# A change to a kernel

A Trainium2 kernel in Tile for eight cores. Each change is traced through the code before it is run; then its result is given, and at the end why.

## The inputs

From the reference program:

~~~python
D_MODEL = 1024
BATCH = 1
SEQ = 512
DEPTH = 1
LRU_WIDTH = 512
LRU_BLOCKS = 8
LRU_BLOCK_DIM = LRU_WIDTH // LRU_BLOCKS
LRU_CONV = 4
LRU_C = 8.0
N_HEADS = 8
HEAD_DIM = 64
ATT_WIDTH = N_HEADS * HEAD_DIM
MIX_WIDTH = LRU_WIDTH + ATT_WIDTH
IN_WIDTH = 2 * LRU_WIDTH + 3 * ATT_WIDTH
MOBA_BLOCK = 256
MOBA_TOPK = 3
Q_CHUNK = 32
D_FF = 3072
FFN_CONV = 3
PLE_DIM = 256
EPS = 1e-6
NEG = -1e30
kernel_name = "hymba_rglru_moba_convffn_ple"
_drawn_inputs = setup_float32
def setup_float32(seed: int = 0) -> dict:
    key = jax.random.key(0)
    ks = jax.random.split(key, 24)
    f32 = jnp.float32
    def nrm(k, shape, scale):
        return jax.random.normal(k, shape, f32) * scale
    def gain(k, shape):
        return 1.0 + 0.05 * jax.random.normal(k, shape, f32)
    u = jax.random.uniform(ks[9], (DEPTH, LRU_WIDTH), f32, 0.9, 0.999)
    a0 = u ** (1.0 / LRU_C)
    lru_lambda = jnp.log(a0) - jnp.log1p(-a0)
    return {
        "x": nrm(ks[0], (BATCH, SEQ, D_MODEL), 1.0),
        "p": nrm(ks[1], (DEPTH, BATCH, SEQ, PLE_DIM), 1.0),
        "ln_mix": gain(ks[2], (DEPTH, D_MODEL)),
        "w_in": nrm(ks[3], (DEPTH, D_MODEL, IN_WIDTH), D_MODEL ** -0.5),
        "conv_w": nrm(ks[4], (DEPTH, LRU_CONV, LRU_WIDTH), LRU_CONV ** -0.5),
        "conv_b": nrm(ks[5], (DEPTH, LRU_WIDTH), 0.01),
        "gate_a_w": nrm(ks[6], (DEPTH, LRU_BLOCKS, LRU_BLOCK_DIM, LRU_BLOCK_DIM), LRU_BLOCK_DIM ** -0.5),
        "gate_a_b": nrm(ks[7], (DEPTH, LRU_WIDTH), 0.01),
        "gate_x_w": nrm(ks[8], (DEPTH, LRU_BLOCKS, LRU_BLOCK_DIM, LRU_BLOCK_DIM), LRU_BLOCK_DIM ** -0.5),
        "gate_x_b": nrm(ks[10], (DEPTH, LRU_WIDTH), 0.01),
        "lru_lambda": lru_lambda,
        "q_gain": gain(ks[11], (DEPTH, HEAD_DIM)),
        "k_gain": gain(ks[12], (DEPTH, HEAD_DIM)),
        "w_out": nrm(ks[13], (DEPTH, MIX_WIDTH, D_MODEL), MIX_WIDTH ** -0.5),
        "ln_ffn": gain(ks[14], (DEPTH, D_MODEL)),
        "w_up": nrm(ks[15], (DEPTH, D_MODEL, 2 * D_FF), D_MODEL ** -0.5),
        "ffn_conv_w": nrm(ks[16], (DEPTH, FFN_CONV, D_FF), FFN_CONV ** -0.5),
        "ffn_conv_b": nrm(ks[17], (DEPTH, D_FF), 0.01),
        "w_down": nrm(ks[18], (DEPTH, D_FF, D_MODEL), D_FF ** -0.5),
        "ln_ple": gain(ks[19], (DEPTH, D_MODEL)),
        "w_ple_gate": nrm(ks[20], (DEPTH, D_MODEL, D_MODEL), D_MODEL ** -0.5),
        "w_ple_proj": nrm(ks[21], (DEPTH, PLE_DIM, D_MODEL), PLE_DIM ** -0.5),
    }
def setup_float32(seed=0):
    import zlib
    import numpy as np
    out = dict(_drawn_inputs(seed))
    spreads = {}
    factors = {'gate_a_b': 64.0,
     'gate_x_b': 60.922,
     'q_gain': 6.474,
     'k_gain': 7.162,
     'ffn_conv_b': 8.0,
     'ln_ple': 7.356,
     'conv_b': 2.798}
    for name, (base, spread) in spreads.items():
        noise = np.random.default_rng([zlib.crc32(name.encode()), seed]).standard_normal(out[name].shape)
        drawn = base * np.exp(spread * noise) if base else spread * noise
        out[name] = __import__('jax').numpy.asarray(drawn.astype(out[name].dtype))
    for name, factor in factors.items():
        out[name] = (out[name] * factor).astype(out[name].dtype)
    return out
def setup_inputs():
    return {k: jnp.asarray(v).astype(jnp.bfloat16) for k, v in setup_float32(0).items()}
~~~

## The kernel

This version passes the check below.

~~~python
import numpy as np
from concourse import mybir
import concourse.bass as bass
from concourse.libnrt import PhysicalAddress
from concourse.replica_groups import get_dma_mask_from_physical, logical_to_physical_core_id
A = mybir.ActivationFunctionType
O = mybir.AluOpType
BF = mybir.dt.bfloat16
HF = mybir.dt.float16
F32 = mybir.dt.float32
AX = mybir.AxisListType
ET = mybir.EngineType
ALL = ("core_a", "core_b", "hbm")
GROUPS = [list(range(8))]
EPS = 1e-6
NEG = -1e30
def input_shard_spec():
    return {
        "p": (None, None, ALL, None),
        "conv_w": (None, None, ALL),
        "conv_b": (None, ALL),
        "gate_a_w": (None, ALL, None, None),
        "gate_a_b": (None, ALL),
        "gate_x_w": (None, ALL, None, None),
        "gate_x_b": (None, ALL),
        "lru_lambda": (None, ALL),
        "ffn_conv_w": (None, None, ALL),
        "ffn_conv_b": (None, ALL),
        "w_down": (None, ALL, None),
    }
def kernel(tc, ins, outs):
    nc = tc.nc
    pid = nc.sync.partition_id()
    pida = nc.gpsimd.partition_id()
    with tc.sbuf_pool(name="sb", bufs=1) as sb, tc.psum_pool(name="ps", bufs=1) as pp:
        with tc.manual_schedule(engines={ET.PE, ET.Activation, ET.DVE, ET.Pool, ET.SP}):
            body(tc, ins, outs, sb, pp, pid, pida)
def body(tc, ins, outs, sb, pp, pid, pida):
    nc = tc.nc
    V, S, G, T, SP = nc.vector, nc.scalar, nc.gpsimd, nc.tensor, nc.sync
    out = outs[0]
    sync = mybir.DependencyInfo(mybir.DependencyClass.Sync, mybir.DependencyReason.SCHED_ONLY)
    def st(shape, dt, name, **kw):
        return sb.tile(shape, dt, name=name, **kw)
    def wk(name, dt=F32):
        return pp.tile([128, 512 if dt == F32 else 1024], dt, name=name, tag="wk", bufs=7)
    def after(ins_, dep):
        tc.add_manual_dep(ins_.ins, dep.ins.name, sync, reason="pace")
    x = ins["x"][0]
    xT = st([128, 8, 512], BF, "xT")
    wi = st([128, 8, 5, 64], BF, "wi")
    wsrc = ins["w_in"][0].rearrange("(k p) (g n) -> p k g n", p=128, g=5)
    for h in (0, 1):
        SP.dma_start_transpose(out=xT[:, 4 * h:4 * h + 4, :], in_=x[:, h * 512:(h + 1) * 512])
    grow = st([8, 128], BF, "grow")
    prow = st([28, 128], BF, "prow")
    pr = st([64, 140], BF, "pr")
    S.preload_act_table_set("natural_log_exp_and_others")
    ident = st([128, 128], BF, "ident")
    G.dma_start(out=grow[:], in_=ins["ln_mix"][0].rearrange("(k p) -> k p", p=128))
    G.memset(ident[:], 0.0)
    G.affine_select(out=ident[:], in_=ident[:], compare_op=O.not_equal, fill=1.0, base=0,
                    pattern=[[-1, 128]], channel_multiplier=1)
    for k in range(4):
        G.dma_start(out=wi[:, k, 0:4, :], in_=wsrc[:, k, 0:4, bass.ds(pida * 64, 64)])
    S.dma_start(out=pr[:, 134:138], in_=ins["conv_w"][0].rearrange("j c -> c j"))
    S.dma_start(out=pr[:, 0:64], in_=ins["gate_a_w"][0, 0])
    S.dma_start(out=pr[:, 64:128], in_=ins["gate_x_w"][0, 0])
    for e, c, name in ((S, 131, "lru_lambda"), (S, 130, "conv_b"), (G, 128, "gate_a_b"), (G, 129, "gate_x_b"),
                       (G, 132, "q_gain"), (G, 133, "k_gain")):
        e.dma_start(out=pr[:, c:c + 1], in_=ins[name][0].unsqueeze(1))
    for k in range(4, 8):
        SP.dma_start(out=wi[:, k, 0:4, :], in_=wsrc[:, k, 0:4, bass.ds(pid * 64, 64)])
    SP.dma_start(out=wi[:, :, 4, :], in_=wsrc[:, :, 4, bass.ds(pid * 64, 64)])
    one1 = st([128, 1], BF, "one1")
    V.memset(one1[:], 1.0 / 128)
    zt = st([128, 512], BF, "zt")
    V.memset(zt[:], 0.0)
    mhalf = st([128, 1], F32, "mhalf")
    V.memset(mhalf[:], -0.5)
    blk = st([128, 128], BF, "blk")
    V.memset(blk[:], 0.0)
    V.memset(blk[0:64, 0:64], 1.0 / 64)
    V.memset(blk[64:128, 64:128], 1.0 / 64)
    onesd = st([128, 128], BF, "onesd")
    V.memset(onesd[:], 1.0 / 1024)
    onesb = st([128, 128], BF, "onesb")
    V.memset(onesb[:], 1.0)
    epst = st([128, 1], F32, "epst")
    V.memset(epst[:], EPS)
    tiny = st([128, 1], F32, "tiny")
    V.memset(tiny[:], 1e-18)
    lnhalf = st([128, 1], F32, "lnhalf")
    V.memset(lnhalf[:], float(0.5 * np.log(0.5)))
    gwr = st([128, 128], BF, "gwr")
    gwi = st([128, 128], BF, "gwi")
    V.memset(gwr[:], 0.0)
    V.memset(gwi[:], 0.0)
    dz = st([64, 4, 192], BF, "dz")
    V.memset(dz[:], 0.0)
    xl = st([64, 515], HF, "xl")
    V.memset(xl[:, 0:3], 0.0)
    qa = st([65, 512], HF, "qa")
    ka = st([65, 512], HF, "ka")
    V.memset(qa[64:65, :], 1.0)
    identh = st([128, 128], HF, "identh")
    V.tensor_copy(identh[:], ident[:])
    onesh = st([128, 128], HF, "onesh")
    V.memset(onesh[:], 1.0)
    vv = st([128, 4, 128], HF, "vv")
    G.memset(vv[:], 1.0)
    ii2 = st([64, 128], BF, "ii2")
    V.tensor_copy(ii2[:, 0:64], ident[0:64, 0:64])
    V.tensor_copy(ii2[:, 64:128], ident[0:64, 0:64])
    sl = 2.0 ** -np.arange(1, 9, dtype=np.float64)
    tab = (sl[:, None] * (np.arange(512)[None, :] - 256)).astype(np.float16)
    tabd = nc.inline_tensor(tab, name="alibi")
    SP.dma_start(out=ka[64:65, :], in_=tabd[bass.ds(pid, 1), :])
    wo = st([128, 8, 1024], BF, "wo")
    wou = ins["w_out"][0].rearrange("(h r p) n -> h p r n", h=2, p=64)
    for r in (0, 1):
        for h in (0, 1):
            SP.dma_start(out=wo[64 * h:64 * h + 64, 4 * r:4 * r + 4, :], in_=wou[h, :, 4 * r:4 * r + 4, :])
    xo = st([64, 1024], BF, "xo")
    SP.dma_start(out=xo[:], in_=x[bass.ds(pid * 64, 64), :])
    po_ = st([64, 256], BF, "po_")
    SP.dma_start(out=po_[:], in_=ins["p"][0, 0])
    SP.dma_start(out=prow[0:8], in_=ins["ln_ffn"][0].rearrange("(k p) -> k p", p=128))
    SP.dma_start(out=prow[8:16], in_=ins["ln_ple"][0].rearrange("(k p) -> k p", p=128))
    SP.dma_start(out=prow[16:25], in_=ins["ffn_conv_w"][0].rearrange("j (k p) -> (j k) p", p=128))
    SP.dma_start(out=prow[25:28], in_=ins["ffn_conv_b"][0].rearrange("(k p) -> k p", p=128))
    wu = st([128, 8, 2, 384], BF, "wu")
    wus = ins["w_up"][0].rearrange("(k p) (g n) -> p k g n", p=128, g=2)
    SP.dma_start(out=wu[:, :, 0, :], in_=wus[:, :, 0, bass.ds(pid * 384, 384)])
    def loadu(h):
        return SP.dma_start(out=wu[:, 4 * h:4 * h + 4, 1, :], in_=wus[:, 4 * h:4 * h + 4, 1, bass.ds(pid * 384, 384)])
    loadu(0)
    loadu(1)
    jt = pp.tile([128, 512], F32, name="jt", tag="jt", bufs=1)
    def warm(n):
        for _ in range(n):
            T.matmul(jt[:], zt[:, 0:128], zt[:], start=True, stop=True)
    rsx = st([128, 4], F32, "rsx")
    sqx = st([128, 8, 512], BF, "sqx")
    sqp = st([128, 5, 512], BF, "sqp")
    xg = st([128, 8, 512], HF, "xg")
    plg, pqk, pmx, pd = wk("plg"), wk("pqk"), wk("pmx"), wk("pd")
    gmix = st([128, 8], F32, "gmix")
    lx = st([128, 512], F32, "lx")
    rb = st([128, 512], F32, "rb")
    rbh = st([128, 512], BF, "rbh")
    rbl = st([128, 512], BF, "rbl")
    ex = st([128, 512], BF, "ex")
    warm(8)
    gp = wk("gp", BF)
    T.transpose(gp[:, 0:8], grow[:], ident[0:8, 0:8])
    V.tensor_copy(gmix[:], gp[:, 0:8])
    warm(2)
    def gainx(k):
        V.tensor_scalar(xg[:, k, :], xT[:, k, :], gmix[:, k:k + 1], None, op0=O.mult)
    def squarex(k):
        if k % 4 == 3:
            V.tensor_tensor(sqx[:, k, :], xT[:, k, :], xT[:, k, :], op=O.mult)
        else:
            S.square(sqx[:, k, :], xT[:, k, :])
    def proj(k):
        for dst, g in ((pqk, 2), (plg, 0)):
            T.matmul(dst[:], wi[:, k, g:g + 2, :].rearrange("p g n -> p (g n)"), xg[:, k, :],
                     start=(k == 0), stop=(k == 7))
    def pair(o, a, b):
        V.tensor_tensor(sqp[:, o, :], a, b, op=O.add)
    squarex(3)
    for k in range(4):
        gainx(k)
    for k in range(3):
        squarex(k)
    pair(0, sqx[:, 0, :], sqx[:, 1, :])
    pair(1, sqx[:, 2, :], sqx[:, 3, :])
    warm(5)
    proj(0)
    proj(1)
    proj(2)
    proj(3)
    T.matmul(pd[:, 0:138], ii2[:], pr[:, 0:138], start=True, stop=True)
    for k in range(4, 7):
        squarex(k)
    par = st([128, 10], F32, "par")
    S.copy(par[:], pd[:, 128:138])
    for h in (0, 64):
        S.copy(gwr[h:h + 64, h:h + 64], pd[h:h + 64, 0:64])
        S.copy(gwi[h:h + 64, h:h + 64], pd[h:h + 64, 64:128])
    for j in range(4):
        G.tensor_scalar(dz[:, j, 64:128], ident[0:64, 0:64], par[0:64, 6 + j:7 + j], None, op0=O.mult)
    squarex(7)
    pair(2, sqp[:, 0, :], sqp[:, 1, :])
    for k in range(4, 8):
        gainx(k)
    pair(3, sqx[:, 4, :], sqx[:, 5, :])
    pair(4, sqx[:, 6, :], sqx[:, 7, :])
    t0 = st([128, 4], F32, "t0")
    S.activation(t0[:, 0:1], par[:, 3:4], A.Abs)
    S.activation(t0[:, 1:2], t0[:, 0:1], A.Exp, scale=-1.0)
    S.activation(t0[:, 2:3], t0[:, 1:2], A.Ln, bias=1.0)
    A1 = st([128, 1], F32, "A1")
    nA1 = st([128, 1], F32, "nA1")
    G.tensor_scalar(t0[:, 3:4], par[:, 3:4], -1.0, 0.0, op0=O.mult, op1=O.max)
    G.tensor_tensor(A1[:], t0[:, 2:3], t0[:, 3:4], op=O.add)
    G.tensor_scalar(nA1[:], A1[:], 4.0, None, op0=O.mult)
    G.tensor_scalar(A1[:], A1[:], -4.0, None, op0=O.mult)
    gb2 = st([128, 2], F32, "gb2")
    G.tensor_scalar(gb2[:], par[:, 0:2], 0.5, None, op0=O.mult)
    gq = st([128, 1], F32, "gq")
    G.tensor_scalar(gq[0:64], par[0:64, 4:5], 0.125, None, op0=O.mult)
    proj(4)
    proj(5)
    for o in (2, 3, 4):
        T.matmul(pmx[:], onesd[:], sqp[:, o, :], start=(o == 2), stop=(o == 4))
    S.activation(lx[:], pmx[:], A.Ln, bias=epst[:])
    S.activation(rb[:], lx[:], A.Exp, scale=-0.5)
    V.tensor_scalar(ex[:], pmx[:], EPS, EPS * EPS, op0=O.mult, op1=O.add)
    G.tensor_copy(rbh[:], rb[:])
    G.tensor_tensor(rbl[:], rb[:], rbh[:], op=O.subtract)
    for k in range(6, 8):
        proj(k)
    sq = st([128, 512], BF, "sq")
    S.square(sq[:], pqk[:])
    pms = wk("pms")
    T.matmul(pms[:], ident[:], ex[:], start=True, stop=False)
    T.matmul(pms[:], blk[:], sq[:], start=False, stop=True)
    V.tensor_tensor(xl[:, 3:515], plg[0:64, :], rb[0:64, :], op=O.mult)
    gs = st([128, 256], F32, "gs")
    V.tensor_tensor(gs[0:64, :], plg[64:128, 0:256], rb[64:128, 0:256], op=O.mult)
    V.tensor_tensor(gs[64:128, :], plg[64:128, 256:512], rb[64:128, 256:512], op=O.mult)
    cmask = st([128, 128], BF, "cmask")
    G.memset(cmask[:], 0.0)
    G.affine_select(out=cmask[:], in_=cmask[:], compare_op=O.is_ge, fill=NEG, base=0,
                    pattern=[[-1, 128]], channel_multiplier=1)
    y = st([128, 512], BF, "y")
    ya = st([128, 8, 64], BF, "ya")
    wd = st([128, 3, 1024], BF, "wd")
    wds = ins["w_down"][0].rearrange("(j p) n -> p j n", p=128)
    wg = st([128, 8, 1024], BF, "wg")
    wgs = ins["w_ple_gate"][0].rearrange("(k p) n -> p k n", p=128)
    wp = st([128, 2, 1024], BF, "wp")
    chunks = [(wg[:, 2 * h:2 * h + 2, :], wgs[:, 2 * h:2 * h + 2, :]) for h in range(4)]
    chunks.insert(2, (wd[:], wds))
    chunks.insert(3, (wp[:], ins["w_ple_proj"][0].rearrange("(k p) n -> p k n", p=128)))
    chunks = chunks[::-1]
    def load(n, dep=None):
        for _ in range(n):
            if chunks:
                o, i = chunks.pop()
                d = SP.dma_start(out=o, in_=i)
                if dep is not None:
                    after(d, dep)
    with tc.collective(replica_groups=GROUPS, shared_outs=[ya[:]], sems=1) as cc:
        (r1,) = cc.sems
        rq = st([128, 512], F32, "rq")
        S.activation(rq[:], pms[:], A.Ln)
        S.activation(rq[:], rq[:], A.Exp, scale=-0.5)
        S.preload_act_table_set("gelu_apprx_tanh_and_others")
        pxc = wk("pxc")
        for j in range(4):
            for h in (0, 1):
                T.matmul(pxc[:, 0:256], dz[:, j, 64 - 64 * h:192 - 64 * h], xl[:, 256 * h + j:256 * h + j + 256],
                         start=(j == 0 and h == 0), stop=(j == 3 and h == 1))
        xc = st([128, 256], BF, "xc")
        V.tensor_scalar(xc[:], pxc[:, 0:256], par[:, 2:3], None, op0=O.add)
        V.scalar_tensor_tensor(qa[0:64, :], pqk[0:64, :], gq[0:64], rq[0:64, :], op0=O.mult, op1=O.mult)
        V.scalar_tensor_tensor(ka[0:64, :], pqk[64:128, :], par[64:128, 5:6], rq[64:128, :], op0=O.mult, op1=O.mult)
        nm = st([128, 4], F32, "nm")
        dgm = st([128, 4, 128], HF, "dgm")
        sc, P = {}, {}
        def score(i):
            n = (i + 1) * 128
            sc[i] = wk("sc")
            T.matmul(sc[i][:, 0:n], qa[0:65, i * 128:(i + 1) * 128], ka[0:65, 0:n], start=True, stop=False)
            T.matmul(sc[i][:, n - 128:n], ident[:], cmask[:], start=False, stop=True)
        def rowmax(i):
            n = (i + 1) * 128
            V.tensor_reduce(nm[:, i:i + 1], sc[i][:, 0:n], axis=AX.X, op=O.max, negate=True)
            V.tensor_scalar(dgm[:, i, :], ident[:], nm[:, i:i + 1], None, op0=O.mult)
        def scoret(j):
            n = (4 - j) * 128
            sc[4 + j] = wk("sct")
            T.matmul(sc[4 + j][:, 0:n], ka[0:65, j * 128:(j + 1) * 128], qa[0:65, j * 128:512], start=True, stop=False)
            T.matmul(sc[4 + j][:, 0:128], cmask[:], ident[:], start=False, stop=False)
            T.matmul(sc[4 + j][:, 0:n], onesh[:], dgm[:, j:4, :].rearrange("p i t -> p (i t)"), start=False, stop=True)
        def expo(j):
            n = (4 - j) * 128
            P[j] = st([128, 512], HF, f"P{j}")
            S.activation(P[j][:, 0:n], sc[4 + j][:, 0:n], A.Exp)
        def pvmul(j):
            T.matmul(po[:, j * 128:512], vv[:, j, :], P[j][:, 0:512 - j * 128], start=False, stop=(j == 0))
        thr = st([128, 256], F32, "thr")
        thi = st([128, 256], F32, "thi")
        tn = st([128, 256], F32, "tn")
        gl = st([128, 256], F32, "gl")
        lt = st([128, 2, 256], F32, "lt")
        zz = st([128, 256], F32, "zz")
        mu = st([128, 256], F32, "mu")
        aa = st([128, 256], F32, "aa")
        ix = st([128, 256], F32, "ix")
        hh = st([128, 256], F32, "hh")
        hl = st([128, 1], F32, "hl")
        rv = st([64, 512], F32, "rv")
        pv, prs = wk("pv"), wk("prs")
        pz = wk("pz")
        def pvproj(i):
            c = slice(i * 128, i * 128 + 128)
            for k in range(8):
                T.matmul(pv[:, i * 64:(i + 1) * 64], xg[:, k, c], wi[:, k, 4, :], start=(k == 0), stop=(k == 7))
        pvproj(0)
        pvproj(1)
        T.matmul(pz[:, 0:256], gwr[:], xc[:], start=True, stop=True)
        T.matmul(pz[:, 256:512], gwi[:], xc[:], start=True, stop=True)
        pvproj(2)
        pvproj(3)
        for i in range(4):
            c = slice(i * 128, i * 128 + 128)
            T.matmul(prs[:, i:i + 1], rbh[:, c], one1[:], start=True, stop=False)
            T.matmul(prs[:, i:i + 1], rbl[:, c], one1[:], start=False, stop=True)
        score(3)
        score(2)
        score(1)
        score(0)
        warm(4)
        rowmax(3)
        rowmax(2)
        S.activation(thr[:], pz[:, 0:256], A.Tanh, bias=gb2[:, 0:1], scale=0.5)
        S.activation(thi[:], pz[:, 256:512], A.Tanh, bias=gb2[:, 1:2], scale=0.5)
        S.activation(tn[:], thr[:], A.Tanh, bias=nA1[:], scale=nA1[:])
        S.activation(gl[:], gs[:], A.Gelu_apprx_tanh)
        S.preload_act_table_set("natural_log_exp_and_others")
        rowmax(1)
        rowmax(0)
        V.tensor_copy(rsx[:], prs[:, 0:4])
        V.tensor_tensor(vv[:, :, 0:64], pv[:, 0:256].rearrange("p (i n) -> p i n", i=4),
                        rsx[:].unsqueeze(2).to_broadcast([128, 4, 64]), op=O.mult)
        V.scalar_tensor_tensor(ix[:], thi[:], 1.0, xc[:], op0=O.add, op1=O.mult)
        xoT = st([128, 8, 64], BF, "xoT")
        pc = st([128, 28], F32, "pc")
        pcp = wk("pcp", BF)
        T.transpose(pcp[:, 0:28], prow[:], ident[0:28, 0:28])
        V.tensor_copy(pc[:], pcp[:, 0:28])
        gffn, gple = pc[:, 0:8], pc[:, 8:16]
        tpo = wk("tpo", BF)
        for k in range(8):
            T.transpose(tpo[:, k * 64:(k + 1) * 64], xo[:, k * 128:(k + 1) * 128], ident[0:64, 0:64])
        V.tensor_copy(xoT[:].rearrange("p k t -> p (k t)"), tpo[:, 0:512])
        ptp = wk("ptp", BF)
        for k in range(2):
            T.transpose(ptp[:, k * 64:(k + 1) * 64], po_[:, k * 128:(k + 1) * 128], ident[0:64, 0:64])
        pT = st([128, 2, 64], BF, "pT")
        V.tensor_copy(pT[:].rearrange("p k t -> p (k t)"), ptp[:, 0:128])
        po = wk("po")
        for j in (3, 2, 1, 0):
            scoret(j)
            warm(2 if j > 1 else 0)
        T.matmul(po[:], zt[:, 0:128], zt[:], start=True, stop=False)
        S.activation(lt[:, 0, :], tn[:], A.Ln, bias=tiny[:])
        expo(3)
        S.activation(lt[:, 1, :], tn[:], A.Ln, bias=1.0)
        V.tensor_tensor(zz[:], lt[:, 0, :], lt[:, 1, :], op=O.subtract)
        expo(2)
        S.activation(aa[:], thr[:], A.Exp, bias=A1[:], scale=A1[:])
        expo(1)
        S.activation(mu[:], zz[:], A.Exp, scale=0.5, bias=lnhalf[:])
        expo(0)
        V.tensor_tensor(mu[:], mu[:], ix[:], op=O.mult)
        V.tensor_scalar(mu[0:64, 0:1], ix[0:64, 0:1], 0.5, None, op0=O.mult)
        for j in (3, 2, 1, 0):
            pvmul(j)
        warm(7)
        for h in (0, 256):
            S.activation(rv[:, h:h + 256], po[64:128, h:h + 256], A.Ln)
        for h in (0, 256):
            S.activation(rv[:, h:h + 256], rv[:, h:h + 256], A.Exp, scale=-1.0)
        V.tensor_tensor_scan(hh[0:64, :], aa[0:64, :], mu[0:64, :], 0.0, op0=O.mult, op1=O.add)
        V.tensor_copy(hl[64:128], hh[0:64, 255:256])
        G.tensor_tensor(y[0:64, 0:256], hh[0:64, :], gl[0:64, :], op=O.mult)
        V.tensor_tensor_scan(hh[64:128, :], aa[64:128, :], mu[64:128, :], hl[64:128], op0=O.mult, op1=O.add)
        G.tensor_tensor(y[0:64, 256:512], hh[64:128, :], gl[64:128, :], op=O.mult)
        for h in (0, 256):
            V.tensor_tensor(y[64:128, h:h + 256], po[0:64, h:h + 256], rv[:, h:h + 256], op=O.mult)
        n = cc.remote_dma_broadcast_einops(ya[:], y[:].rearrange("p (s f) -> p s f", s=8), remote_sem=r1,
                                           rearrange="R p S f -> S p R f")
        cc.wait_inc(r1, n, acquire=[ya[:]])
    ua = [st([128, 8, 128], BF, f"ua{q}") for q in range(4)]
    ra = st([128, 8, 64], F32, "ra")
    h1 = st([128, 8, 64], F32, "h1")
    def fc(tap, j):
        return pc[:, 16 + 3 * tap + j:17 + 3 * tap + j]
    sqh = st([128, 8, 64], BF, "sqh")
    def sumsq(h, hsrc, pm):
        for mm in range(4 * h, 4 * h + 4):
            T.matmul(pm[:, 0:64], onesd[:], sqh[:, mm, :], start=(mm == 0), stop=(mm == 7))
    def rstd(name, pm):
        rs = st([128, 64], F32, name)
        S.activation(rs[:], pm[:, 0:64], A.Ln, bias=epst[:])
        S.activation(rs[:], rs[:], A.Exp, scale=-0.5)
        return rs
    uav = [u[:].rearrange("p r (k t) -> p r k t", k=2) for u in ua]
    def up(dst, g, j, qs=(0, 1, 2, 3)):
        for q in qs:
            for k in (0, 1):
                T.matmul(dst[:], wu[:, 2 * q + k, g, j * 128:(j + 1) * 128], uav[q][:, :, k, :],
                         start=(q == 0 and k == 0), stop=(q == 3 and k == 1))
    with tc.collective(replica_groups=GROUPS, shared_outs=[u[:] for u in ua] + [ra[:]], sems=5) as cc:
        for q in range(4):
            m2 = slice(2 * q, 2 * q + 2)
            ph = wk("ph")
            for m in (0, 1):
                for r in range(8):
                    T.matmul(ph[:, m * 64:(m + 1) * 64], wo[:, r, (2 * q + m) * 128:(2 * q + m + 1) * 128],
                             ya[:, r, :], start=(r == 0), stop=(r == 7))
            V.tensor_tensor(h1[:, m2, :], ph[:, 0:128].rearrange("p (m t) -> p m t", m=2), xoT[:, m2, :], op=O.add)
            u = st([128, 2, 64], BF, f"u2{q}")
            V.tensor_tensor(u[:], h1[:, m2, :], gffn[:, m2].unsqueeze(2).to_broadcast([128, 2, 64]), op=O.mult)
            if q % 2:
                m4 = slice(2 * q - 2, 2 * q + 2)
                S.square(sqh[:, m4, :], h1[:, m4, :])
            n = cc.remote_dma_broadcast_einops(ua[q][:], u[:].rearrange("p k t -> p (k t)"), remote_sem=cc.sems[q],
                                               repeat="R p f -> S p R f")
        pg, pvv, ge = {}, {}, {}
        pg[0], pg[1] = wk("pg"), wk("pg")
        cc.wait_inc(cc.sems[0], n, acquire=[ua[0][:]])
        pm = wk("pm")
        sumsq(0, h1, pm)
        up(pg[0], 0, 0, (0,))
        sumsq(1, h1, pm)
        up(pg[1], 0, 1, (0,))
        rs1 = rstd("rs1", pm)
        S.preload_act_table_set("gelu_apprx_tanh_and_others")
        cc.remote_dma_broadcast_einops(ra[:], rs1[:], remote_sem=cc.sems[4], repeat="R p f -> S p R f")
        for q in range(1, 4):
            cc.wait_inc(cc.sems[q], n, acquire=[ua[q][:]])
        cc.wait_inc(cc.sems[4], n, acquire=[ra[:]])
    load(6, cc.last_trigger)
    act = [st([128, 512], BF, f"act{j}") for j in range(3)]
    parts = [(0, 1), (2, 3), (4, 5), (6,), (7,)]
    rt = [st([128, 8, 64 * len(ms)], HF, f"rt{q}") for q, ms in enumerate(parts)]
    dp = [st([128, 8, len(ms), 64], HF, f"dp{q}") for q, ms in enumerate(parts)]
    with tc.collective(replica_groups=GROUPS, shared_outs=[a[:] for a in rt], sems=5) as cc:
        raf = ra[:].rearrange("p r t -> p (r t)")
        def conv(j):
            gr = st([128, 512], F32, f"gr{j}", **({"tag": f"x{j}"} if j < 2 else {}))
            V.tensor_tensor(gr[:], pg[j][:], raf, op=O.mult)
            gc = st([128, 512], F32, f"gc{j}", **({"tag": f"x{2 + j}"} if j < 2 else {}))
            V.tensor_scalar(gc[:], gr[:], fc(2, j), fc(3, j), op0=O.mult, op1=O.add)
            V.scalar_tensor_tensor(gc[:, 1:512], gr[:, 0:511], fc(1, j), gc[:, 1:512], op0=O.mult, op1=O.add)
            V.scalar_tensor_tensor(gc[:, 2:512], gr[:, 0:510], fc(0, j), gc[:, 2:512], op0=O.mult, op1=O.add)
            ge[j] = st([128, 512], BF if j == 2 else F32, f"ge{j}")
            if j == 2:
                S.activation(ge[j][:], gc[:], A.Gelu_apprx_tanh)
            else:
                S.activation(gc[:], gc[:], A.Gelu_apprx_tanh)
                G.tensor_tensor(ge[j][:], gc[:], raf, op=O.mult)
        def gainw(ks):
            for k in ks:
                if k in (4, 5):
                    G.tensor_scalar(wg[:, k, :], wg[:, k, :], gple[:, k:k + 1], None, op0=O.mult)
                else:
                    S.activation(wg[:, k, :], wg[:, k, :], A.Copy, scale=gple[:, k:k + 1])
        def glu(j):
            if j == 2:
                vr = st([128, 512], BF, "vr")
                V.tensor_tensor(vr[:], pvv[j][:], raf, op=O.mult)
                V.tensor_tensor(act[j][:], vr[:], ge[j][:], op=O.mult)
            else:
                V.tensor_tensor(act[j][:], pvv[j][:], ge[j][:], op=O.mult)
        pdn = {}
        def down(m, js):
            if m not in pdn:
                pdn[m] = wk("pdn")
            for j in js:
                T.matmul(pdn[m][:], wd[:, j, m * 128:(m + 1) * 128], act[j][:], start=(j == 0), stop=(j == 2))
        def flush(m):
            q = min(m // 2, 3) + (m == 7)
            o = dp[q][:, :, m - parts[q][0], :]
            i = pdn[m][:].rearrange("p (s t) -> p s t", s=8)
            if m in (1, 3):
                V.tensor_copy(o, i)
            else:
                S.copy(o, i)
            if m == parts[q][-1]:
                n = cc.remote_dma_broadcast_einops(rt[q][:], dp[q][:].rearrange("p s m t -> p s (m t)"),
                                                   remote_sem=cc.sems[q], rearrange="R p S f -> S p R f")
                cc.wait_inc(cc.sems[q], n, acquire=[rt[q][:]])
        up(pg[0], 0, 0, (1,))
        up(pg[1], 0, 1, (1,))
        up(pg[0], 0, 0, (2, 3))
        up(pg[1], 0, 1, (2, 3))
        gainw((0, 1))
        conv(0)
        pg[2], pvv[0], pvv[1], pvv[2] = wk("pg"), wk("pvv"), wk("pvv"), wk("pvv")
        up(pg[2], 0, 2)
        gainw((2,))
        conv(1)
        gainw((4, 5))
        gainw((3,))
        up(pvv[0], 1, 0)
        conv(2)
        up(pvv[1], 1, 1)
        glu(0)
        up(pvv[2], 1, 2)
        ppt = pp.tile([128, 512], F32, name="ppt", tag="jt", bufs=1)
        for h in (0, 1):
            for k in range(2):
                T.matmul(ppt[64 * h:64 * h + 64, :], pT[:, k, :], wp[:, k, 512 * h:512 * h + 512],
                         start=(k == 0), stop=(k == 1))
        pph = st([128, 512], HF, "pph")
        S.mul(pph[:], ppt[:], 0.5)
        glu(1)
        gainw((6, 7))
        glu(2)
        for j in (0, 1):
            for m in range(4):
                down(m, (j,))
        for m in range(4):
            down(m, (2,))
            flush(m)
        for m in range(4, 8):
            down(m, (0, 1, 2))
            flush(m)
    om = [st([128, 256], BF, f"om{c}") for c in (0, 1)]
    oa = [st([128, 7, 256], BF, "oa0"), st([128, 7, 256], BF, "oa1")]
    for c in (0, 1):
        G.memset(oa[c][:], 0.0)
    h2 = st([128, 8, 64], HF, "h2")
    base = st([128, 512], HF, "base")
    sq2 = st([128, 8, 2, 64], BF, "sq2")
    th = st([128, 512], HF, "th")
    msc = st([128, 1], F32, "msc")
    rsc = st([128, 1], F32, "rsc")
    with tc.collective(replica_groups=GROUPS, shared_outs=[o[:] for o in oa], sems=2) as cc:
        ph2 = {}
        def collect_v(q):
            ms = slice(parts[q][0], parts[q][-1] + 1)
            t1 = st([128, 4, 128], HF, f"t1{q}")
            t2 = st([128, 2, 128], HF, f"t2{q}")
            t3 = st([128, 128], HF, f"t3{q}")
            V.tensor_tensor(t1[:], rt[q][:, 0:4, :], rt[q][:, 4:8, :], op=O.add)
            V.tensor_tensor(t2[:], t1[:, 0:2, :], t1[:, 2:4, :], op=O.add)
            V.tensor_tensor(t3[:], t2[:, 0, :], t2[:, 1, :], op=O.add)
            V.tensor_tensor(h2[:, ms, :], t3[:].rearrange("p (m t) -> p m t", t=64), h1[:, ms, :], op=O.add)
            S.square(sq2[:, ms, :, :], h2[:, ms, :].unsqueeze(2).to_broadcast([128, len(parts[q]), 2, 64]))
        def collect(q):
            w = 64 * len(parts[q])
            ph2[q] = wk("ph2") if q < 4 else pp.tile([128, 512], F32, name="ph24", tag="jt", bufs=1)
            for r in range(8):
                T.matmul(ph2[q][:, 0:w], ident[:], rt[q][:, r, :], start=(r == 0), stop=(r == 7))
            ms = slice(parts[q][0], parts[q][-1] + 1)
            V.tensor_tensor(h2[:, ms, :], ph2[q][:, 0:w].rearrange("p (m t) -> p m t", t=64), h1[:, ms, :], op=O.add)
            S.square(sq2[:, ms, :, :], h2[:, ms, :].unsqueeze(2).to_broadcast([128, len(parts[q]), 2, 64]))
        def gate(q):
            for k in parts[q]:
                for h in (0, 1):
                    T.matmul(pgt[64 * h:64 * h + 64, :], h2[:, k, :], wg[:, k, 512 * h:512 * h + 512],
                             start=(k == 0), stop=(k == 7))
                T.transpose(hT[64 * (k // 4):64 * (k // 4) + 64, 128 * (k % 4):128 * (k % 4) + 128], h2[:, k, :], identh[:])
        def stat(q):
            for k in parts[q]:
                T.matmul(pmc[:, 0:1], sq2[:, k, :, :].rearrange("p a t -> p (a t)"), onesd[:, 0:1],
                         start=(k == 0), stop=(k == 7))
        pgt, hT, pmc = wk("pgt"), wk("hT", HF), wk("pmc")
        collect_v(0)
        collect_v(1)
        gate(0)
        collect(2)
        gate(1)
        V.tensor_tensor(base[0:64, :], hT[0:64, 0:512], pph[0:64, :], op=O.add)
        collect(3)
        collect(4)
        stat(0)
        stat(1)
        stat(2)
        gate(2)
        stat(3)
        stat(4)
        V.tensor_scalar(msc[:], pmc[:, 0:1], 4.0, 4.0 * EPS, op0=O.mult, op1=O.add)
        G.tensor_tensor(rsc[:], msc[:], mhalf[:], op=O.pow)
        gate(3)
        gate(4)
        V.tensor_tensor(base[64:128, :], hT[64:128, 0:512], pph[64:128, :], op=O.add)
        for c in (0, 1):
            f = slice(256 * c, 256 * c + 256)
            S.activation(th[:, f], pgt[:, f], A.Tanh, scale=rsc[:])
        for c in (0, 1):
            f = slice(256 * c, 256 * c + 256)
            V.tensor_tensor(th[:, f], th[:, f], pph[:, f], op=O.mult)
            V.tensor_tensor(om[c][:], th[:, f], base[:, f], op=O.add)
        dst = out[0].rearrange("(r t) (h c f) -> c h t r f", t=64, h=2, c=2)
        for c in (0, 1):
            for h in (0, 1):
                S.dma_start(out=dst[c, h, :, 0], in_=om[c][64 * h:64 * h + 64])
        for arm in tc.SwitchCoreId([ET.Pool], n=128):
            rank = arm.logical % 8
            phys = [logical_to_physical_core_id(arm.logical - rank + r) for r in range(8)]
            root = PhysicalAddress.from_phys(phys[0])
            if not rank:
                cc.wait_entry_barrier(synchronizes=[o[:] for o in oa])
            for c in (0, 1):
                if rank:
                    cc.remote_dma(oa[c][:, rank - 1, :], om[c][:], remote_sem=cc.sems[c], pid=root.pnc, routing_id=root.rid,
                                  dma_engine_mask=get_dma_mask_from_physical(phys[rank], phys[0]))
            for c in (0, 1):
                if not rank:
                    n = sum(get_dma_mask_from_physical(q, phys[0]).bit_count() for q in phys[1:])
                    cc.wait_inc(cc.sems[c], n, acquire=[oa[c][:]])
        for c in (0, 1):
            for h in (0, 1):
                SP.dma_start(out=dst[c, h, :, 1:8], in_=oa[c][64 * h:64 * h + 64])
~~~

## The check

Each version is built for the chip and then run in the instruction-level simulator with its race detector on. The run must end, and the outputs must be finite and agree with the reference within bounds. A version can fail by a data race, a semaphore race, a deadlock, NaN or inf, wrong values, a read of memory that it has not written, or a refusal by the build. The simulator fills memory that was never written with NaN and refuses most reads of bytes that still belong to an earlier tile. Tile gives a tile its slot at its first write; tiles of one tag take their slots in the order in which the code first writes them, while other ready work may be reordered; a deadlock over slots is found when the kernel is built.

## Change 1, to the kernel above

~~~diff
--- before.py
+++ after.py
@@ -181,22 +181,38 @@
     proj(1)
     proj(2)
     proj(3)
-    T.matmul(pd[:, 0:138], ii2[:], pr[:, 0:138], start=True, stop=True)
     for k in range(4, 7):
         squarex(k)
-    par = st([128, 10], F32, "par")
-    S.copy(par[:], pd[:, 128:138])
-    for h in (0, 64):
-        S.copy(gwr[h:h + 64, h:h + 64], pd[h:h + 64, 0:64])
-        S.copy(gwi[h:h + 64, h:h + 64], pd[h:h + 64, 64:128])
     for j in range(4):
-        G.tensor_scalar(dz[:, j, 64:128], ident[0:64, 0:64], par[0:64, 6 + j:7 + j], None, op0=O.mult)
+        G.tensor_scalar(dz[:, j, 64:128], ident[0:64, 0:64], pr[:, 134 + j:135 + j], None, op0=O.mult)
     squarex(7)
     pair(2, sqp[:, 0, :], sqp[:, 1, :])
     for k in range(4, 8):
         gainx(k)
     pair(3, sqx[:, 4, :], sqx[:, 5, :])
     pair(4, sqx[:, 6, :], sqx[:, 7, :])
+    proj(4)
+    proj(5)
+    for o in (2, 3, 4):
+        T.matmul(pmx[:], onesd[:], sqp[:, o, :], start=(o == 2), stop=(o == 4))
+    S.activation(lx[:], pmx[:], A.Ln, bias=epst[:])
+    S.activation(rb[:], lx[:], A.Exp, scale=-0.5)
+    V.tensor_scalar(ex[:], pmx[:], EPS, EPS * EPS, op0=O.mult, op1=O.add)
+    G.tensor_copy(rbh[:], rb[:])
+    G.tensor_tensor(rbl[:], rb[:], rbh[:], op=O.subtract)
+    for k in range(6, 8):
+        proj(k)
+    T.matmul(pd[:, 0:138], ii2[:], pr[:, 0:138], start=True, stop=True)
+    par = st([128, 10], F32, "par")
+    S.copy(par[:], pd[:, 128:138])
+    for h in (0, 64):
+        S.copy(gwr[h:h + 64, h:h + 64], pd[h:h + 64, 0:64])
+        S.copy(gwi[h:h + 64, h:h + 64], pd[h:h + 64, 64:128])
+    sq = st([128, 512], BF, "sq")
+    S.square(sq[:], pqk[:])
+    pms = wk("pms")
+    T.matmul(pms[:], ident[:], ex[:], start=True, stop=False)
+    T.matmul(pms[:], blk[:], sq[:], start=False, stop=True)
     t0 = st([128, 4], F32, "t0")
     S.activation(t0[:, 0:1], par[:, 3:4], A.Abs)
     S.activation(t0[:, 1:2], t0[:, 0:1], A.Exp, scale=-1.0)
@@ -211,22 +227,6 @@
     G.tensor_scalar(gb2[:], par[:, 0:2], 0.5, None, op0=O.mult)
     gq = st([128, 1], F32, "gq")
     G.tensor_scalar(gq[0:64], par[0:64, 4:5], 0.125, None, op0=O.mult)
-    proj(4)
-    proj(5)
-    for o in (2, 3, 4):
-        T.matmul(pmx[:], onesd[:], sqp[:, o, :], start=(o == 2), stop=(o == 4))
-    S.activation(lx[:], pmx[:], A.Ln, bias=epst[:])
-    S.activation(rb[:], lx[:], A.Exp, scale=-0.5)
-    V.tensor_scalar(ex[:], pmx[:], EPS, EPS * EPS, op0=O.mult, op1=O.add)
-    G.tensor_copy(rbh[:], rb[:])
-    G.tensor_tensor(rbl[:], rb[:], rbh[:], op=O.subtract)
-    for k in range(6, 8):
-        proj(k)
-    sq = st([128, 512], BF, "sq")
-    S.square(sq[:], pqk[:])
-    pms = wk("pms")
-    T.matmul(pms[:], ident[:], ex[:], start=True, stop=False)
-    T.matmul(pms[:], blk[:], sq[:], start=False, stop=True)
     V.tensor_tensor(xl[:, 3:515], plg[0:64, :], rb[0:64, :], op=O.mult)
     gs = st([128, 256], F32, "gs")
     V.tensor_tensor(gs[0:64, :], plg[64:128, 0:256], rb[64:128, 0:256], op=O.mult)
@@ -253,6 +253,7 @@
                 d = SP.dma_start(out=o, in_=i)
                 if dep is not None:
                     after(d, dep)
+    load(1)
     with tc.collective(replica_groups=GROUPS, shared_outs=[ya[:]], sems=1) as cc:
         (r1,) = cc.sems
         rq = st([128, 512], F32, "rq")
@@ -332,12 +333,32 @@
         S.activation(tn[:], thr[:], A.Tanh, bias=nA1[:], scale=nA1[:])
         S.activation(gl[:], gs[:], A.Gelu_apprx_tanh)
         S.preload_act_table_set("natural_log_exp_and_others")
+        S.activation(lt[:, 0, :], tn[:], A.Ln, bias=tiny[:])
+        S.activation(lt[:, 1, :], tn[:], A.Ln, bias=1.0)
         rowmax(1)
         rowmax(0)
+        V.tensor_tensor(zz[:], lt[:, 0, :], lt[:, 1, :], op=O.subtract)
         V.tensor_copy(rsx[:], prs[:, 0:4])
         V.tensor_tensor(vv[:, :, 0:64], pv[:, 0:256].rearrange("p (i n) -> p i n", i=4),
                         rsx[:].unsqueeze(2).to_broadcast([128, 4, 64]), op=O.mult)
         V.scalar_tensor_tensor(ix[:], thi[:], 1.0, xc[:], op0=O.add, op1=O.mult)
+        po = wk("po")
+        for j in (3, 2, 1, 0):
+            scoret(j)
+            warm(2 if j > 1 else 0)
+        T.matmul(po[:], zt[:, 0:128], zt[:], start=True, stop=False)
+        expo(3)
+        expo(2)
+        S.activation(aa[:], thr[:], A.Exp, bias=A1[:], scale=A1[:])
+        expo(1)
+        S.activation(mu[:], zz[:], A.Exp, scale=0.5, bias=lnhalf[:])
+        expo(0)
+        V.tensor_tensor(mu[:], mu[:], ix[:], op=O.mult)
+        V.tensor_scalar(mu[0:64, 0:1], ix[0:64, 0:1], 0.5, None, op0=O.mult)
+        for j in (3, 2, 1, 0):
+            pvmul(j)
+        warm(5)
+        warm(2)
         xoT = st([128, 8, 64], BF, "xoT")
         pc = st([128, 28], F32, "pc")
         pcp = wk("pcp", BF)
@@ -348,30 +369,12 @@
         for k in range(8):
             T.transpose(tpo[:, k * 64:(k + 1) * 64], xo[:, k * 128:(k + 1) * 128], ident[0:64, 0:64])
         V.tensor_copy(xoT[:].rearrange("p k t -> p (k t)"), tpo[:, 0:512])
+        warm(1)
         ptp = wk("ptp", BF)
         for k in range(2):
             T.transpose(ptp[:, k * 64:(k + 1) * 64], po_[:, k * 128:(k + 1) * 128], ident[0:64, 0:64])
         pT = st([128, 2, 64], BF, "pT")
         V.tensor_copy(pT[:].rearrange("p k t -> p (k t)"), ptp[:, 0:128])
-        po = wk("po")
-        for j in (3, 2, 1, 0):
-            scoret(j)
-            warm(2 if j > 1 else 0)
-        T.matmul(po[:], zt[:, 0:128], zt[:], start=True, stop=False)
-        S.activation(lt[:, 0, :], tn[:], A.Ln, bias=tiny[:])
-        expo(3)
-        S.activation(lt[:, 1, :], tn[:], A.Ln, bias=1.0)
-        V.tensor_tensor(zz[:], lt[:, 0, :], lt[:, 1, :], op=O.subtract)
-        expo(2)
-        S.activation(aa[:], thr[:], A.Exp, bias=A1[:], scale=A1[:])
-        expo(1)
-        S.activation(mu[:], zz[:], A.Exp, scale=0.5, bias=lnhalf[:])
-        expo(0)
-        V.tensor_tensor(mu[:], mu[:], ix[:], op=O.mult)
-        V.tensor_scalar(mu[0:64, 0:1], ix[0:64, 0:1], 0.5, None, op0=O.mult)
-        for j in (3, 2, 1, 0):
-            pvmul(j)
-        warm(7)
         for h in (0, 256):
             S.activation(rv[:, h:h + 256], po[64:128, h:h + 256], A.Ln)
         for h in (0, 256):
~~~

### Trace

1. The diff, hunk by hunk.
 - First hunk: the `pd` matmul, `par`, the `gwr`/`gwi` copies, `sq` and `pms` move behind `proj(6)`, `proj(7)`. `dz` now takes its scalar from `pr[:, 134 + j:135 + j]` (BF, SBUF) instead of `par` (F32).
 - Second hunk: `proj(4)` to `pms` leaves its old place behind the `t0`/`gq` group.
 - Third hunk: `load(1)` before the first collective.
 - Fourth hunk: both `lt` Ln calls and `zz` move up. `po`, `scoret`, `expo`, `pvmul` move ahead of `pcp`, `tpo`; `warm(7)` becomes 5 and 2.
 - Fifth hunk: `warm(1)` before `ptp`, and the old block goes.

2. Who writes the new `dz` scalar? `S.dma_start(out=pr[:, 134:138], in_=ins["conv_w"]...)` fills columns 134 to 137 on all 64 partitions. j=0 reads column 134 and j=3 reads 137. Formerly `par` column 6+j came from `pd[:, 128:138]`, thus `pr` column 134+j through a 0/1 matrix: same numbers, exact in F32. The DMA precedes the reads in program order, so Tile orders them. Columns 138 and 139 stay unwritten and unread.

3. Is a BF pointer scalar legal on Pool? `ident`, `pr` and `dz` all lie in SBUF and start at partition 0; 134·2 = 268 bytes is element-aligned. The Trainium skill, VectorE: DVE Perf Modes, allows a [P, 1] scalar of its own 1-, 2- or 4-byte dtype, converted on load, but speaks of the Vector engine. For Pool the Trainium skill does not say. Every other pointer scalar in this code is F32, so this operand form has no precedent here. No printed line refuses it; a residue of doubt remains.

4. Are `par`, `gwr` and `gwi` still written before use? Their copies now follow `proj(7)`. The first reads of `par` are `t0`, `A1`, `gb2` and `gq`, all printed after the copies; `xc`, `ka` and the `pz` matmuls are later still. `pms` reads `ex` and `sq`, both written before it. `t0` runs Abs, Exp, Ln before the gelu preload, as required.

5. Can the front reorder cycle? PE runs proj 4, 5, `pmx`, proj 6, 7, `pd`, `pms`. ACT runs squares, `lx`, `rb`, `par`, `gwr`/`gwi`, `sq`, `t0`. Pool runs `dz`, `rbh`, `rbl`, `A1`. Each wait points at an earlier printed line, so no cycle.

6. Tag "wk", 7 slots, by first write: gp, pqk, plg, pmx, pd, pms, pxc, pv, pz, prs, sc3, sc2, sc1, sc0, sct×4, po, pcp, tpo, ptp. The order of pmx and pd swapped. pv is the eighth and takes gp's slot, freed by `gmix`. At sc0 the live set is pv, pz, prs and four sc: seven, with pqk, pms and pxc already finished by `ka`, `rq` and `xc`.

7. Do `sct` tiles find slots? The first needs one of the seven. The last readers are rowmax 3 to 0, `thi`, `rsx` and `vv`, all printed above `scoret`. The four sct, po, pcp and tpo make seven; ptp, the eighth, needs one of them freed, and sct of j=3 is freed by `expo(3)`, printed before it. The `ph` tiles come after the `y` products, which end po. No first write waits on a later line.

8. Does hunk four cycle on V and ACT? `zz` waits for two Ln of `tn`, which waits for `pz`, issued before the scores. `vv` and `ix` follow on V. `scoret` needs `dgm`, all written by then. `mu` needs `zz`; V's product needs `mu` and `ix`. PE then transposes; V copies `pc`, `xoT` and `pT` before the scans. `lt`, `zz` and `aa` tiles are created earlier, and `po` is bound before `pvmul` runs. Ln comes after the log/exp preload. The chain closes.

9. What does `load(1)` fetch? The reversed list pops `wg[:, 0:2, :]`; `load(6, cc.last_trigger)` then finds five left, guarded by `if chunks`. Each chunk loads once; `gainw((0, 1))` follows. No other tile owns those bytes.

10. `po` still starts with the zero matmul over 512 columns, then adds through `pvmul` to `stop=(j == 0)`. `warm` writes only `jt`, its last call before `ppt` takes that slot.

11. Forecast: slots, orders and values all close. The riskiest new access is the BF scalar on Pool; its bytes close with the `conv_w` DMA line, its dtype only by the general conversion rule. A pass is expected, with a build refusal as the remaining risk.

Verdict before the run: it passes the check (chance of passing: 81 in 100).

### Result

The version passed the check.

## Why change 1 passed

A near version read memory that it had not written, or went out of bounds:

~~~text
concourse.bass_interp.WorkerFailure: Worker process crashed during simulation: 1 (exit code 1), 2 (exit code 1), 3 (exit code 1), 4 (exit code 1), 5 (exit code 1), 6 (exit code 1), 7 (exit code 1), 8 (exit code 1)
Worker 1 raised RuntimeError: Attempt to read data for sbuf tensor lt_345 (id: 67) accessed memory that's uninitialized
(The other workers' errors are in this exception's `raised`, and on stderr.)
~~~

From that version to this one:

~~~diff
--- before.py
+++ after.py
@@ -334,4 +334,6 @@
         S.activation(gl[:], gs[:], A.Gelu_apprx_tanh)
         S.preload_act_table_set("natural_log_exp_and_others")
+        S.activation(lt[:, 0, :], tn[:], A.Ln, bias=tiny[:])
+        S.activation(lt[:, 1, :], tn[:], A.Ln, bias=1.0)
         rowmax(1)
         rowmax(0)
@@ -346,6 +348,4 @@
             warm(2 if j > 1 else 0)
         T.matmul(po[:], zt[:, 0:128], zt[:], start=True, stop=False)
-        S.activation(lt[:, 0, :], tn[:], A.Ln, bias=tiny[:])
-        S.activation(lt[:, 1, :], tn[:], A.Ln, bias=1.0)
         expo(3)
         expo(2)
~~~

The easiest place to break is the move of `V.tensor_tensor(zz[:], lt[:, 0, :], lt[:, 1, :], op=O.subtract)` up behind `rowmax(0)`. The tile `lt` has only two writers, `S.activation(lt[:, 0, :], tn[:], A.Ln, bias=tiny[:])` and the same call on `lt[:, 1, :]` with `bias=1.0`. In this version both stand right after `S.preload_act_table_set("natural_log_exp_and_others")`, so they precede `zz` in the code and the subtraction has a producer to wait for.

The near version left both Ln calls after `T.matmul(po[:], zt[:, 0:128], zt[:], start=True, stop=False)`, while `zz` already stood above the `scoret` calls. Its read of `lt` therefore had no earlier write, and the run stopped with "sbuf tensor lt_345 ... accessed memory that's uninitialized". The message names the tile but not the reader; the subtraction into `zz` is the only instruction that reads `lt`, so it is the reader.

The deciding rule comes from the code and the message: a read's wait for its writer is derived only from a write that is already traced, so a read placed above its writer gets none. In the kernel before change 1 the two Ln calls and `zz` sat in one block, each call above the subtraction, which protected them.

The trace in hindsight. The forecast was right. Step 8 decided it: "`zz` waits for two Ln of `tn`" is the relation that the near version broke, though the step did not quote the two Ln lines.

Step 1 is false in "`sq` and `pms` move behind `proj(6)`, `proj(7)`": they already stood behind both, and what changed is that they now precede the `t0` group. Step 4 is false in "The first reads of `par` are `t0`, `A1`, `gb2` and `gq`": `A1` reads only `t0` columns 2 and 3.

The result settles step 3's doubt for build and simulator: the BF scalar on Pool was accepted. On a chip it was not run.

To carry over. When a reader is moved up within a hand-ordered block, check that every writer of each operand still stands above it, since a read with no earlier write has nothing to wait for.
